# Transformer trunk layer: spatial gating and gated delta-rule branches with norms

A Trainium2 kernel in Tile, and a series of changes to it. Each change is traced through the code, then its result is given.

`stream` walks the weight jobs in units of two 128-row blocks: sync-queue DMAs load `raw`, ScalarE and VectorE split it into a high part `wh` and a low part `wl`, and TensorE accumulates three products per block in `acc` banks, `LEAD` units behind the split. After each unit but the last five `step` advances two lanes of Python generators, which issue the epilogues: activations, layer norm, spatial gating and convolutions on lane 0, constants, `ba_gen` and the chunked delta rule of `dn_gen` on lane 1. The pools `pb`, `pa`, `pc` and `pd` follow one another in the SBUF left by `cst`, `xtp` and `wp`, and the lanes are drained before each is closed. `dn_gen` inverts sixteen 64x64 diagonal blocks on VectorE and joins them on TensorE through the two-slot `side` banks. The framework derives the semaphores from tile accesses, and a tag's slots are handed out in the code's order of first writes.

## The inputs

The reference program's inputs, by name, type and shape:

~~~text
x: float32 [1, 256, 4096]
norm_g: float32 [1, 4096]
w_in: float32 [1, 4096, 22560]
conv_w: float32 [1, 4, 6144]
a_log: float32 [1, 16]
dt_bias: float32 [1, 16]
dn_norm_g: float32 [1, 128]
ln_g: float32 [1, 2048]
ln_b: float32 [1, 2048]
w_s: float32 [1, 16, 128, 128]
b_s: float32 [1, 16, 128]
w_br_gmlp: float32 [1, 2048, 4096]
w_br_dn: float32 [1, 2048, 4096]
w_out: float32 [1, 4096, 4096]
final_g: float32 [4096]
~~~

## The kernel

This version passes the check below.

~~~python
from contextlib import ExitStack
import numpy as np
import concourse.bass as bass
import concourse.tile as tile
from concourse import mybir
from concourse._compat import with_exitstack
F32 = mybir.dt.float32
F32R = mybir.dt.float32r
AF = mybir.ActivationFunctionType
ALU = mybir.AluOpType
AX = mybir.AxisListType
PSUM = bass.MemoryType.PSUM
DRAM = bass.MemoryType.DRAM
P = 128
S = 256
D = 4096
KT = D // P
W = D // 2
NC = 512
EPS = 1e-6
U0, V0, ZG0, Q0, K0, VV0, ZD0, BA0, GG0, GD0 = (
    0, 2048, 4096, 6144, 8192, 10240, 12288, 14336, 14368, 18464)
KPD = 2
LEAD = 3
BLK = 64
TAIL = 5
WARM = 9
class Job:
    def __init__(self, w, col, nk, src, done, before=None):
        self.w, self.col, self.nk, self.src = w, col, nk, src
        self.done, self.before = done, before
@with_exitstack
def trunk(ctx, tc, t):
    nc = tc.nc
    V, A, T, G = nc.vector, nc.scalar, nc.tensor, nc.gpsimd
    cst = ctx.enter_context(tc.tile_pool(name="cst", bufs=1))
    xtp = ctx.enter_context(tc.tile_pool(name="xtp", bufs=1))
    wp = ctx.enter_context(tc.tile_pool(name="wp", bufs=4))
    dr = ctx.enter_context(tc.tile_pool(name="dr", bufs=1, space=DRAM))
    pm = ctx.enter_context(tc.tile_pool(name="pm", bufs=6, space=PSUM))
    ps = ctx.enter_context(tc.tile_pool(name="ps", bufs=2, space=PSUM))
    def bank():
        return ps.tile([P, 512], F32, name="side")
    ng = cst.tile([P, KT], F32, name="ng")
    warm = cst.tile([P, 1], F32, name="warm")
    V.memset(warm, 0.0)
    A.copy(warm, warm)
    wz = wp.tile([P, KPD, NC], F32R, name="wl")[:, 0]
    V.memset(wz.bitcast(F32), 0.0)
    wb = bank()
    for _ in range(WARM):
        T.matmul(wb, lhsT=wz[:, 0:P], rhs=wz, start=True, stop=True)
    xs = [xtp.tile([P, 2, 4, S], F32R, name=f"xs{k}") for k in range(KT // 4)]
    ident = cst.tile([P, P], F32, name="ident")
    upr = cst.tile([P, P], F32, name="upr")
    low = cst.tile([P, P], F32, name="low")
    lowr = cst.tile([P, P], F32R, name="lowr")
    ones = cst.tile([P, P], F32, name="ones")
    half = cst.tile([P, 8], F32, name="half")
    rstd = cst.tile([P, 2], F32, name="rstd")
    dng = cst.tile([P, P], F32, name="dng")
    alog = cst.tile([P, 16], F32, name="alog")
    dtb = cst.tile([P, 16], F32, name="dtb")
    beta = cst.tile([P, 2, 16], F32, name="beta")
    gl = cst.tile([P, 2, 16], F32, name="gl")
    glh = cst.tile([P, 2, 16], F32R, name="glh")
    gll = cst.tile([P, 2, 16], F32R, name="gll")
    gam = cst.tile([P, 16], F32, name="gam")
    kdec = cst.tile([P, 16], F32, name="kdec")
    ygs = [dr.tile([P, 4, S], F32, name=f"ygs{c}") for c in range(4)]
    yds = [dr.tile([P, 4, S], F32, name=f"yds{c}") for c in range(4)]
    pres = {(q, g): dr.tile([S + 3, NC], F32, name=f"pre{q}{g}") for q in "kqv" for g in range(4)}
    sgs = [dr.tile([P, 2, NC], F32, name=f"sgs{c}") for c in range(16)]
    V.memset(ones, 1.0)
    V.memset(half, -0.5)
    def after(tiles, src):
        for x in tiles:
            G.tensor_copy(x, src[0:x.shape[0]])
    def rs(out, in_, n):
        G.tensor_tensor(out=out, in0=in_, in1=half[:, 0:n], op=ALU.pow)
    lanes = [[], []]
    wait = [0, 0]
    def step():
        for i, q in enumerate(lanes):
            if wait[i] > 0:
                wait[i] -= 1
                continue
            while q:
                try:
                    n = next(q[0])
                    wait[i] = (n or 1) - 1
                    break
                except StopIteration:
                    q.pop(0)
    def drain(only=None):
        while any(q for i, q in enumerate(lanes) if only is None or i in only):
            step()
    def done_by(what):
        if lanes[0] or lanes[1]:
            print("unfinished before", what, [[g.__name__ for g in q] for q in lanes])
        drain()
    def heads(b):
        return b.rearrange("p (h e) -> p h e", h=4)
    def turn(dst, src, tmp):
        V.transpose(out=tmp, in_=src)
        yield
        for d in range(4):
            for r in range(4):
                c = (r + d) % 4
                o, i = dst[c * 32:(c + 1) * 32, :, r * 32:(r + 1) * 32], tmp[r * 32:(r + 1) * 32, :, c * 32:(c + 1) * 32]
                if d == 0:
                    V.tensor_copy(o, i)
                else:
                    A.copy(o, i)
            if d % 2:
                yield
    pend = []
    def fetch(job, k, apart=False):
        raw = wp.tile([P, KPD, NC], F32, name="raw", bufs=5)
        src = job.w[k * P:(k + KPD) * P, job.col:job.col + NC].rearrange("(k p) c -> p k c", p=P)
        if apart:
            for kk in range(KPD):
                nc.sync.dma_start(out=raw[:, kk], in_=src[:, kk])
        else:
            nc.sync.dma_start(out=raw, in_=src)
        return raw
    def split0(raw):
        h = wp.tile([P, KPD, NC], F32R, name="wh")
        l = wp.tile([P, KPD, NC], F32R, name="wl")
        r = xraw.pop(0)
        for kk in range(KPD):
            (V.tensor_copy if kk == 0 else A.copy)(h[:, kk], raw[:, kk])
            V.tensor_tensor(out=l[:, kk], in0=raw[:, kk], in1=h[:, kk].bitcast(F32), op=ALU.subtract)
            split_xk(r, kk, kk)
        return h, l
    def split(raw, end=False):
        pool, tag = (pd, "e") if end else (wp, "")
        h = pool.tile([P, KPD, NC], F32R, name="wh" + tag, bufs=TAIL if end else 4)
        l = pool.tile([P, KPD, NC], F32R, name="wl" + tag, bufs=TAIL if end else 4)
        A.copy(h, raw)
        V.tensor_tensor(out=l, in0=raw, in1=h.bitcast(F32), op=ALU.subtract)
        return h, l
    def mms(job, k, h, l, acc, ms=(0, 1)):
        for kk in range(KPD):
            a, r = job.src(k + kk)
            f, e = k + kk == 0, k + kk == job.nk - 1
            for m in ms:
                xh = a[:, 0, r, m * P:(m + 1) * P]
                xl = a[:, 1, r, m * P:(m + 1) * P]
                T.matmul(acc[m], lhsT=xh, rhs=h[:, kk], start=f, stop=False)
                T.matmul(acc[m], lhsT=xh, rhs=l[:, kk], start=False, stop=False)
                T.matmul(acc[m], lhsT=xl, rhs=h[:, kk], start=False, stop=e)
    def stream():
        units = [(j, k) for j in jobs for k in range(0, j.nk, KPD)]
        raws, sp, acc, late = {}, {}, None, []
        for i in range(len(units) + LEAD):
            if i == 0:
                for n in range(4):
                    raws[n] = fetch(*units[n], n == 0)
                    first_x(n)
            elif i + 3 < len(units):
                first_x(i + 3)
                raws[i + 3] = fetch(*units[i + 3])
            if i < len(units):
                if i == 0:
                    sp[i] = split0(raws.pop(i))
                else:
                    split_x(i)
                    sp[i] = split(raws.pop(i), i >= len(units) - TAIL)
            n = i - LEAD
            if n >= 0:
                j, k = units[n]
                if k == 0:
                    if j.before:
                        j.before()
                    acc = [pm.tile([P, 512], F32, name="acc") for _ in range(2)]
                u = sp.pop(n)
                if n < len(units) - TAIL:
                    mms(j, k, *u, acc)
                    if k + KPD == j.nk:
                        j.done(acc)
                    step()
                else:
                    drain()
                    mms(j, k, *u, acc, (0,))
                    late.append((k, u))
        j.done(acc, 0)
        for k, u in late:
            mms(j, k, *u, acc, (1,))
        j.done(acc, 1)
    phb = ExitStack()
    pb = phb.enter_context(tc.tile_pool(name="pb", bufs=1))
    xraw = {}
    def first_x(i):
        if i < KT // KPD:
            xraw[i] = pb.tile([P, KPD, S], F32, name="xraw", bufs=4)
            src = t["xT"][i * KPD * P:(i + 1) * KPD * P, :].rearrange("(k p) s -> p k s", p=P)
            if i == 0:
                nc.scalar.dma_start(out=ng, in_=t["norm_g"])
                nc.scalar.dma_start(out=xraw[i][:, 0], in_=src[:, 0])
                nc.sync.dma_start(out=xraw[i][:, 1], in_=src[:, 1])
            else:
                nc.sync.dma_start(out=xraw[i], in_=src)
    def split_x(i):
        if i < KT // KPD:
            r = xraw.pop(i)
            for kk in range(KPD):
                split_xk(r, kk, i * KPD + kk)
    def split_xk(r, kk, k):
        g = ng[:, k:k + 1]
        h, l = xs[k // 4][:, 0, k % 4], xs[k // 4][:, 1, k % 4]
        A.activation(h, r[:, kk], AF.Copy, scale=g)
        V.scalar_tensor_tensor(out=l, in0=r[:, kk], scalar=g, in1=h.bitcast(F32),
                               op0=ALU.mult, op1=ALU.subtract)
    lng = pb.tile([P, W], F32, name="lng")
    lnb = pb.tile([P, W], F32, name="lnb")
    wst = pb.tile([P, 16, P], F32, name="wst")
    bs = pb.tile([P, 16], F32, name="bs")
    vg = [pb.tile([P, W], F32, name=f"vg{m}") for m in range(2)]
    vsum = pb.tile([P, 8], F32, name="vsum")
    st = pb.tile([P, 16], F32, name="st")
    def norm_gen():
        yield 12
        xend = xs[KT // 4 - 1][:, 1, 3, S - 1:S].bitcast(F32)
        for m in range(2):
            for c in range(8):
                xt = pb.tile([P, NC], F32, name="xt", bufs=3)
                if m == 0 and c < 3:
                    after([xt[:, 0:1]], xend)
                nc.sync.dma_start(out=xt, in_=t["x"][m * P:(m + 1) * P, c * NC:(c + 1) * NC])
                yield
                A.activation(xt, xt, AF.Square, accum_out=st[:, m * 8 + c:m * 8 + c + 1])
        yield
        ss = cst.tile([P, 2], F32, name="ss")
        V.tensor_reduce(out=ss, in_=st.rearrange("p (m c) -> p m c", m=2), axis=AX.X, op=ALU.add)
        V.tensor_scalar(out=ss, in0=ss, scalar1=1.0 / D, scalar2=EPS, op0=ALU.mult, op1=ALU.add)
        rs(rstd, ss, 2)
        yield
    def const_gen():
        yield 36
        zz = pb.tile([3, NC], F32, name="zz")
        after([lng[:, 0:1], lnb[:, 0:1], wst[:, 0, 0:1], bs[:, 0:1], dng[:, 0:1], alog[:, 0:1], dtb[:, 0:1],
               ident[:, 0:1], upr[:, 0:1], low[:, 0:1], zz[:, 0:1]], rstd[:, 1:2])
        nc.sync.dma_start(out=ident, in_=t["ident"])
        nc.sync.dma_start(out=lng, in_=t["ln_g"].partition_broadcast(P))
        yield 2
        nc.sync.dma_start(out=lnb, in_=t["ln_b"].partition_broadcast(P))
        yield 2
        nc.sync.dma_start(out=wst, in_=t["w_sT"])
        yield 2
        G.memset(wst[64:P, :, 0:64], 0.0)
        nc.sync.dma_start(out=bs, in_=t["b_sT"])
        nc.sync.dma_start(out=dng, in_=t["dn_norm_g"].partition_broadcast(P))
        yield 2
        nc.sync.dma_start(out=alog, in_=t["a_log"].partition_broadcast(P))
        nc.sync.dma_start(out=dtb, in_=t["dt_bias"].partition_broadcast(P))
        yield 2
        nc.sync.dma_start(out=upr, in_=t["upr"])
        nc.sync.dma_start(out=low, in_=t["low"])
        G.memset(zz, 0.0)
        yield 4
        V.tensor_copy(lowr, low)
        for p in pres.values():
            nc.sync.dma_start(out=p[0:3], in_=zz)
            yield
    lanes[0].append(norm_gen())
    lanes[1].append(const_gen())
    def done_v(c):
        def f(acc):
            def gen():
                for m in range(2):
                    A.activation(vg[m][:, c * NC:(c + 1) * NC], acc[m], AF.Gelu,
                                 scale=rstd[:, m:m + 1], accum_out=vsum[:, m * 4 + c:m * 4 + c + 1])
                yield
                if c == 3:
                    yield from ln_gen()
            lanes[0].append(gen())
        return f
    def ln_gen():
        mu = pb.tile([P, 2], F32, name="mu")
        s2 = pb.tile([P, 8], F32, name="s2")
        V.tensor_reduce(out=mu, in_=vsum.rearrange("p (m c) -> p m c", m=2), axis=AX.X, op=ALU.add)
        V.tensor_scalar(out=mu, in0=mu, scalar1=1.0 / W, scalar2=None, op0=ALU.mult)
        for m in range(2):
            for c in range(4):
                v = vg[m][:, c * NC:(c + 1) * NC]
                V.tensor_scalar(out=v, in0=v, scalar1=mu[:, m:m + 1], scalar2=None, op0=ALU.subtract)
                j = pb.tile([P, NC], F32, name="xt", bufs=3)
                A.activation(j, v, AF.Square, accum_out=s2[:, m * 4 + c:m * 4 + c + 1])
                yield
        r = pb.tile([P, 2], F32, name="r")
        V.tensor_reduce(out=r, in_=s2.rearrange("p (m c) -> p m c", m=2), axis=AX.X, op=ALU.add)
        V.tensor_scalar(out=r, in0=r, scalar1=1.0 / W, scalar2=EPS, op0=ALU.mult, op1=ALU.add)
        r2 = pb.tile([P, 2], F32, name="r2")
        rs(r2, r, 2)
        yield 2
        for c in range(4):
            for m in range(2):
                v = vg[m][:, c * NC:(c + 1) * NC]
                V.scalar_tensor_tensor(out=v, in0=v, scalar=r2[:, m:m + 1],
                                       in1=lng[:, c * NC:(c + 1) * NC], op0=ALU.mult, op1=ALU.mult)
                V.tensor_tensor(out=v, in0=v, in1=lnb[:, c * NC:(c + 1) * NC], op=ALU.add)
                yield
    gu = {}
    def done_u(c):
        def f(acc):
            u = pb.tile([P, 2, NC], F32, name="gu", bufs=2)
            gu[c] = u
            def gen():
                for m in range(2):
                    A.activation(u[:, m], acc[m], AF.Gelu, scale=rstd[:, m:m + 1])
                yield
            lanes[0].append(gen())
        return f
    def done_z(c):
        def f(acc):
            z = pb.tile([P, 2, NC], F32, name="zt", bufs=2)
            def gen():
                for m in range(2):
                    A.activation(z[:, m], acc[m], AF.Silu, scale=rstd[:, m:m + 1])
                yield
                u = gu.pop(c)
                for m in range(2):
                    V.tensor_tensor(out=z[:, m], in0=z[:, m], in1=u[:, m], op=ALU.mult)
                    b = bank()
                    for i in range(4):
                        g = c * 4 + i
                        T.matmul(b[:, i * P:(i + 1) * P], lhsT=wst[:, g], rhs=vg[m][:, g * P:(g + 1) * P],
                                 start=True, stop=True)
                    yield
                    for i in range(4):
                        g = c * 4 + i
                        o = z[:, m, i * P:(i + 1) * P]
                        V.scalar_tensor_tensor(out=o, in0=b[:, i * P:(i + 1) * P], scalar=bs[:, g:g + 1],
                                               in1=o, op0=ALU.add, op1=ALU.mult)
                    yield
                for m in range(2):
                    zm = heads(z[:, m])
                    yield from turn(zm, zm, pb.tile([P, 4, P], F32, name="yt", bufs=2))
                    nc.sync.dma_start(out=ygs[c][:, :, m * P:(m + 1) * P], in_=zm)
            lanes[0].append(gen())
        return f
    def ba_gen():
        w = pb.tile([P, KT, 32], F32, name="gu", bufs=2)
        nc.sync.dma_start(out=w, in_=t["w_in"][:, BA0:BA0 + 32].rearrange("(k p) c -> p k c", p=P))
        yield 6
        hl = pb.tile([P, KT + 1, 2, 32], F32R, name="bahl")
        V.memset(hl[:, KT].bitcast(F32), 0.0)
        A.copy(hl[:, 0:KT, 0], w)
        yield
        V.tensor_tensor(out=hl[:, 0:KT, 1], in0=w, in1=hl[:, 0:KT, 0].bitcast(F32), op=ALU.subtract)
        yield 2
        b = bank()
        for k in range(KT):
            T.matmul(b, lhsT=hl[:, k:k + 2].rearrange("p k e c -> p (k e c)"), rhs=xs[k // 4][:, :, k % 4],
                     start=k == 0, stop=k == KT - 1)
            if k % 4 == 3:
                yield
        bt = pb.tile([BLK, 2, S], F32, name="bt")
        A.copy(bt, b[0:BLK].rearrange("p (e s) -> p e s", e=2))
        yield 2
        b = bank()
        for m in range(2):
            T.transpose(out=b[:, m * P:m * P + BLK], in_=bt[:, 0, m * P:(m + 1) * P], identity=ident[0:BLK, 0:BLK])
            T.transpose(out=b[:, m * P + BLK:(m + 1) * P], in_=bt[:, 1, m * P:(m + 1) * P],
                        identity=ident[0:BLK, 0:BLK])
        yield
        bv = b[:, 0:S].rearrange("p (m c) -> p m c", m=2)
        ba = pb.tile([P, 2, 32], F32, name="ba")
        A.copy(ba, bv[:, :, 32:64])
        V.tensor_tensor(out=ba, in0=ba, in1=bv[:, :, 64:96], op=ALU.add)
        V.tensor_tensor(out=ba, in0=ba, in1=bv[:, :, 0:32], op=ALU.add)
        z = pb.tile([P, 2, 16], F32, name="z")
        for m in range(2):
            A.activation(beta[:, m], ba[:, m, 0:16], AF.Sigmoid, scale=rstd[:, m:m + 1])
            V.scalar_tensor_tensor(out=z[:, m], in0=ba[:, m, 16:32], scalar=rstd[:, m:m + 1],
                                   in1=dtb, op0=ALU.mult, op1=ALU.add)
        yield
        zp = pb.tile([P, 2, 16], F32, name="zp")
        V.tensor_scalar(out=zp, in0=z, scalar1=0.0, scalar2=None, op0=ALU.max)
        u = pb.tile([P, 2, 16], F32, name="u")
        V.scalar_tensor_tensor(out=u, in0=zp, scalar=-2.0, in1=z, op0=ALU.mult, op1=ALU.add)
        A.activation(u, u, AF.Exp)
        ea = pb.tile([P, 16], F32, name="ea")
        A.activation(ea, alog, AF.Exp)
        yield
        q = pb.tile([P, 2, 16], F32, name="q")
        V.tensor_scalar(out=q, in0=u, scalar1=2.0, scalar2=None, op0=ALU.add)
        V.reciprocal(q, q)
        V.tensor_tensor(out=q, in0=q, in1=u, op=ALU.mult)
        q2 = pb.tile([P, 2, 16], F32, name="q2")
        V.tensor_tensor(out=q2, in0=q, in1=q, op=ALU.mult)
        p = pb.tile([P, 2, 16], F32, name="p")
        V.tensor_scalar(out=p, in0=q2, scalar1=1.0 / 19, scalar2=1.0 / 17, op0=ALU.mult, op1=ALU.add)
        for n in (15, 13, 11, 9, 7, 5, 3, 1):
            V.tensor_tensor(out=p, in0=p, in1=q2, op=ALU.mult)
            V.tensor_scalar(out=p, in0=p, scalar1=1.0 / n, scalar2=None, op0=ALU.add)
        V.tensor_tensor(out=p, in0=p, in1=q, op=ALU.mult)
        V.scalar_tensor_tensor(out=p, in0=p, scalar=2.0, in1=zp, op0=ALU.mult, op1=ALU.add)
        for m in range(2):
            V.scalar_tensor_tensor(out=gl[:, m], in0=p[:, m], scalar=-1.0, in1=ea, op0=ALU.mult, op1=ALU.mult)
        yield
        V.tensor_copy(glh, gl)
        V.tensor_tensor(out=gll, in0=gl, in1=glh.bitcast(F32), op=ALU.subtract)
        b = bank()
        T.matmul(b[:, 0:16], lhsT=upr, rhs=gl[:, 1], start=True, stop=True)
        T.matmul(b[:, 16:32], lhsT=low, rhs=gl[:, 0], start=True, stop=True)
        A.activation(gam, b[:, 0:16], AF.Exp)
        A.activation(kdec, b[:, 16:32], AF.Exp)
        yield
    pha = ExitStack()
    pa = None
    def open_a():
        nonlocal pa
        done_by("b")
        phb.close()
        pa = pha.enter_context(tc.tile_pool(name="pa", bufs=1))
    kTs, qTs, ktk, vtk, zgs = {}, {}, {}, {}, {}
    def tok4():
        return pa.tile([P, 2, NC], F32, name="tok4", bufs=4)
    def tmp2():
        return pa.tile([P, 4, P], F32, name="tmp2", bufs=4)
    def bc(a):
        return a.unsqueeze(2).broadcast_to([P, 4, P])
    def done_conv(kind, g):
        c0 = {"q": 0, "k": W, "v": 2 * W}[kind] + g * NC
        pre = pres[kind, g]
        def f(acc):
            def gen():
                x = (tok4() if kind == "q" else
                     pa.tile([P, 2, NC], F32, name=kind + "tok", bufs=2 if kind == "v" else 1))
                for m in range(2):
                    A.activation(x[:, m], acc[m], AF.Copy, scale=rstd[:, m:m + 1])
                yield
                nc.sync.dma_start(out=pre[3:].rearrange("(m p) c -> p m c", m=2), in_=x)
                yield
                for i in (3, 0, 1, 2):
                    cw = pa.tile([P, NC], F32, name="cw", bufs=2)
                    nc.sync.dma_start(out=cw, in_=t["conv_w"][i, c0:c0 + NC].partition_broadcast(P))
                    if i < 3:
                        h = tok4()
                        nc.sync.dma_start(out=h, in_=pre[i:i + S].rearrange("(m p) c -> p m c", m=2))
                    yield 2
                    for m in range(2):
                        if i == 3:
                            V.tensor_tensor(out=x[:, m], in0=x[:, m], in1=cw, op=ALU.mult)
                        else:
                            V.tensor_tensor(out=h[:, m], in0=h[:, m], in1=cw, op=ALU.mult)
                            V.tensor_tensor(out=x[:, m], in0=x[:, m], in1=h[:, m], op=ALU.add)
                yield
                A.activation(x, x, AF.Silu)
                if kind == "v":
                    vtk[g] = x
                    return
                ss = pa.tile([P, 2, 4], F32, name="ss" + kind)
                for m in range(2):
                    sq = tmp2()
                    A.activation(sq, heads(x[:, m]), AF.Square)
                    V.tensor_reduce(out=ss[:, m], in_=sq, axis=AX.X, op=ALU.add)
                yield
                sf = ss.rearrange("p m h -> p (m h)")
                V.tensor_scalar(out=sf, in0=sf, scalar1=EPS, scalar2=None, op0=ALU.add)
                r = pa.tile([P, 2, 4], F32, name="r" + kind)
                rf = r.rearrange("p m h -> p (m h)")
                rs(rf, sf, 8)
                if kind == "q":
                    G.tensor_scalar(out=rf, in0=rf, scalar1=float(P) ** -0.5, scalar2=None, op0=ALU.mult)
                yield 2
                xT = pa.tile([P, 4, S], F32, name=kind + "T")
                for m in range(2):
                    V.tensor_tensor(out=heads(x[:, m]), in0=heads(x[:, m]), in1=bc(r[:, m]), op=ALU.mult)
                    yield from turn(xT[:, :, m * P:(m + 1) * P], heads(x[:, m]), tmp2())
                if kind == "k":
                    ktk[g], kTs[g] = x, xT
                else:
                    qTs[g] = xT
                    lanes[1].append(dn_gen(g))
                yield
            lanes[0].append(gen())
        return f
    def done_zd(g):
        def f(acc):
            z = pa.tile([P, 2, 4, P], F32, name="zg", bufs=2)
            zgs[g] = z
            def gen():
                for m in range(2):
                    A.activation(z[:, m], acc[m].rearrange("p (h e) -> p h e", h=4), AF.Silu,
                                 scale=rstd[:, m:m + 1])
                yield
                V.tensor_tensor(out=z.rearrange("p m h e -> p (m h) e"), in0=z.rearrange("p m h e -> p (m h) e"),
                                in1=dng.unsqueeze(1).broadcast_to([P, 8, P]), op=ALU.mult)
                yield
            lanes[0].append(gen())
        return f
    def dn_gen(g):
        kT, qT, kt, vt = kTs.pop(g), qTs.pop(g), ktk.pop(g), vtk.pop(g)
        h0 = g * 4
        bp = beta[:, :, h0:h0 + 4]
        nts, ats = [], []
        nscr = dr.tile([16, BLK, BLK], F32, name="nscr", bufs=2)
        for m in range(2):
            gh = pa.tile([P, 4, P], F32R, name="tmp2", bufs=4)
            gw = pa.tile([P, 4, P], F32R, name="tmp2", bufs=4)
            for dst, src in ((gh, glh), (gw, gll)):
                V.tensor_tensor(out=dst, in0=upr.unsqueeze(1).broadcast_to([P, 4, P]),
                                in1=bc(src.bitcast(F32)[:, m, h0:h0 + 4]), op=ALU.mult)
            yield 2
            b = bank()
            T.matmul(b, lhsT=lowr, rhs=gh.rearrange("p h e -> p (h e)"), start=True, stop=False)
            T.matmul(b, lhsT=lowr, rhs=gw.rearrange("p h e -> p (h e)"), start=False, stop=True)
            dt = tmp2()
            A.activation(dt, heads(b), AF.Exp)
            V.tensor_tensor(out=dt, in0=dt, in1=upr.unsqueeze(1).broadcast_to([P, 4, P]), op=ALU.mult)
            yield
            nt = pa.tile([P, 4, P], F32, name=f"nt{m}")
            at = pa.tile([P, 4, P], F32, name=f"at{m}")
            ms = slice(m * P, (m + 1) * P)
            for q in range(2):
                b = bank()
                for i in range(2):
                    h = q * 2 + i
                    T.matmul(b[:, i * S:i * S + P], lhsT=kT[:, h, ms], rhs=kT[:, h, ms], start=True, stop=True)
                    T.matmul(b[:, i * S + P:i * S + S], lhsT=kT[:, h, ms], rhs=qT[:, h, ms], start=True, stop=True)
                yield
                bv = b.rearrange("p (i c e) -> p i c e", i=2, c=2)
                for i in range(2):
                    h = q * 2 + i
                    V.scalar_tensor_tensor(out=nt[:, h], in0=bv[:, i, 0], scalar=bp[:, m, h:h + 1],
                                           in1=dt[:, h], op0=ALU.mult, op1=ALU.mult)
                V.tensor_tensor(out=at[:, q * 2:q * 2 + 2], in0=bv[:, :, 1], in1=dt[:, q * 2:q * 2 + 2], op=ALU.mult)
                yield
            nts.append(nt)
            ats.append(at)
        yield
        for m in range(2):
            for i in range(2):
                nc.sync.dma_start(
                    out=nscr.rearrange("(m i h) a b -> m i a h b", m=2, i=2)[m, i],
                    in_=nts[m][i * BLK:(i + 1) * BLK, :, i * BLK:(i + 1) * BLK])
        nl = pa.tile([P, BLK, BLK], F32, name="big")
        xs = pa.tile([P, 8, BLK], F32, name="xs")
        tm = pa.tile([P, 8, BLK], F32, name="tm")
        nc.sync.dma_start(out=xs, in_=t["delta"])
        yield 3
        for c in range(8):
            nc.sync.dma_start(out=nl[c * 16:(c + 1) * 16], in_=nscr)
            if c % 2:
                yield
        yield 6
        done = 0.0
        for j in range(BLK - 1):
            n = BLK - 1 - j
            tv = tm[:, :, 0:n]
            V.tensor_tensor(out=tv, in0=xs[:, :, j:j + 1].broadcast_to([P, 8, n]),
                            in1=nl[:, j, j + 1:].unsqueeze(1).broadcast_to([P, 8, n]), op=ALU.mult)
            V.tensor_tensor(out=xs[:, :, j + 1:], in0=xs[:, :, j + 1:], in1=tv, op=ALU.subtract)
            done += 2 * (8 * n / 0.96 + 70)
            if done > (700 if lanes[0] else 1250):
                done = 0.0
                yield
        xscr = dr.tile([16, BLK, BLK], F32, name="xscr", bufs=2)
        big = pa.tile([P, 8, 4, P], F32, name="big")
        xts, os, w, st_ = [big[:, 0], big[:, 1]], [big[:, 2], big[:, 3]], big[:, 4], big[:, 5]
        G.memset(big[:, 0:2], 0.0)
        yield 2
        for c in range(8):
            nc.sync.dma_start(out=xscr[:, c * 8:(c + 1) * 8], in_=xs[c * 16:(c + 1) * 16])
            if c % 2:
                yield
        yield 3
        for m in range(2):
            for i in range(2):
                nc.sync.dma_start(
                    out=xts[m][i * BLK:(i + 1) * BLK, :, i * BLK:(i + 1) * BLK],
                    in_=xscr.rearrange("(m i h) a b -> m i a h b", m=2, i=2)[m, i])
            yield
        yield 4
        x0 = [tmp2() for _ in range(2)]
        for m in range(2):
            a, u = xts[m][0:BLK, :, 0:BLK], x0[m][BLK:P, :, 0:BLK]
            V.transpose(out=u, in_=a)
        yield
        for m in range(2):
            u, o = x0[m][BLK:P, :, 0:BLK], x0[m][0:BLK, :, 0:BLK]
            for r in range(2):
                for c in range(2):
                    (V.tensor_copy if r == c else A.copy)(
                        o[c * 32:(c + 1) * 32, :, r * 32:(r + 1) * 32],
                        u[r * 32:(r + 1) * 32, :, c * 32:(c + 1) * 32])
        yield 2
        b = bank()
        for m in range(2):
            for h in range(4):
                o = (m * 4 + h) * BLK
                T.matmul(b[BLK:P, o:o + BLK], lhsT=nts[m][0:BLK, h, BLK:P], rhs=x0[m][0:BLK, h, 0:BLK],
                         start=True, stop=True)
        nx = tmp2()
        A.copy(nx[BLK:P], heads(b[BLK:P]))
        yield 2
        nx = nx.rearrange("p h e -> p (h e)")
        b = bank()
        for m in range(2):
            for h in range(4):
                o = (m * 4 + h) * BLK
                T.matmul(b[0:BLK, o:o + BLK], lhsT=nx[BLK:P, o:o + BLK], rhs=xts[m][BLK:P, h, BLK:P],
                         start=True, stop=True)
        for m in range(2):
            A.mul(xts[m][0:BLK, :, BLK:P],
                  b[0:BLK, m * S:(m + 1) * S].rearrange("p (h e) -> p h e", h=4), -1.0)
        yield 2
        for m in range(2):
            v, xt, nt, at, o = heads(vt[:, m]), xts[m], nts[m], ats[m], os[m]
            ms = slice(m * P, (m + 1) * P)
            if m == 1:
                b = bank()
                for h in range(4):
                    T.matmul(b[:, h * P:(h + 1) * P], lhsT=kT[:, h, ms], rhs=st_[:, h], start=True, stop=True)
                ks = tmp2()
                V.tensor_tensor(out=ks, in0=heads(b), in1=bc(gam[:, h0:h0 + 4]), op=ALU.mult)
                V.tensor_tensor(out=v, in0=v, in1=ks, op=ALU.subtract)
                yield 2
            b = bank()
            for h in range(4):
                T.matmul(b[:, h * P:(h + 1) * P], lhsT=xt[:, h], rhs=v[:, h], start=True, stop=True)
            V.tensor_tensor(out=w, in0=heads(b), in1=bc(bp[:, m]), op=ALU.mult)
            if m == 0:
                wk = tmp2()
                V.tensor_tensor(out=wk, in0=w, in1=bc(kdec[:, h0:h0 + 4]), op=ALU.mult)
            yield 2
            b = bank()
            for h in range(4):
                T.matmul(b[:, h * P:(h + 1) * P], lhsT=at[:, h], rhs=w[:, h], start=True, stop=True)
            if m == 0:
                A.copy(o, heads(b))
                yield
                b = bank()
                for h in range(4):
                    T.matmul(b[:, h * P:(h + 1) * P], lhsT=kt[:, 0, h * P:(h + 1) * P], rhs=wk[:, h], start=True, stop=True)
                A.copy(st_, heads(b))
                yield 2
            else:
                b2 = bank()
                for h in range(4):
                    T.matmul(b2[:, h * P:(h + 1) * P], lhsT=qT[:, h, ms], rhs=st_[:, h], start=True, stop=True)
                V.tensor_tensor(out=o, in0=heads(b2), in1=bc(gam[:, h0:h0 + 4]), op=ALU.mult)
                V.tensor_tensor(out=o, in0=o, in1=heads(b), op=ALU.add)
                yield 2
        s2 = pa.tile([P, 2, 4], F32, name="s2")
        for m in range(2):
            sq = tmp2()
            A.activation(sq, os[m], AF.Square)
            V.tensor_reduce(out=s2[:, m], in_=sq, axis=AX.X, op=ALU.add)
            yield
        V.tensor_scalar(out=s2, in0=s2, scalar1=1.0 / P, scalar2=EPS, op0=ALU.mult, op1=ALU.add)
        r = pa.tile([P, 2, 4], F32, name="r8")
        rs(r.rearrange("p m h -> p (m h)"), s2.rearrange("p m h -> p (m h)"), 8)
        yield
        zg = zgs.pop(g)
        for m in range(2):
            o = os[m]
            V.tensor_tensor(out=o, in0=o, in1=bc(r[:, m]), op=ALU.mult)
            V.tensor_tensor(out=o, in0=o, in1=zg[:, m], op=ALU.mult)
            yield
        for m in range(2):
            yield from turn(os[m], os[m], tmp2())
            nc.sync.dma_start(out=yds[g][:, :, m * P:(m + 1) * P], in_=os[m])
    def done_gate(i):
        def f(acc):
            z = (pc.tile([P, 2, NC], F32, name="sg", bufs=4) if pc else
                 tok4())
            def gen():
                for m in range(2):
                    A.activation(z[:, m], acc[m], AF.Sigmoid, scale=rstd[:, m:m + 1])
                yield
                nc.sync.dma_start(out=sgs[i], in_=z)
            lanes[0].append(gen())
        return f
    phc = ExitStack()
    pc = None
    ys = {}
    def open_c():
        nonlocal pc
        done_by("a")
        pha.close()
        pc = phc.enter_context(tc.tile_pool(name="pc", bufs=1))
        def gen():
            for i in range(8):
                yr = pc.tile([P, 4, S], F32, name="yr", bufs=1)
                nc.sync.dma_start(out=yr, in_=(ygs + yds)[i])
                ys[i] = pc.tile([P, 2, 4, S], F32R, name=f"ys{i}")
                yield 2
                A.copy(ys[i][:, 0], yr)
                yield
                V.tensor_tensor(out=ys[i][:, 1], in0=yr, in1=ys[i][:, 0].bitcast(F32), op=ALU.subtract)
                yield
        lanes[1].append(gen())
    sig, part = {}, {}
    def before_br(i):
        def f():
            sig[i] = pc.tile([P, 2, NC], F32, name="sg", bufs=4)
            nc.sync.dma_start(out=sig[i], in_=sgs[i])
        return f
    def done_br(i):
        d, second = i // 2, i % 2
        def f(acc):
            s = sig.pop(i)
            def gen():
                for m in range(2):
                    V.tensor_tensor(out=s[:, m], in0=acc[m], in1=s[:, m], op=ALU.mult)
                if not second:
                    part[d] = s
                    yield
                    return
                q = part.pop(d)
                for m in range(2):
                    V.tensor_tensor(out=s[:, m], in0=s[:, m], in1=q[:, m], op=ALU.add)
                yield
                tt = pc.tile([P, 2, 4, P], F32, name="yr", bufs=1)
                for m in range(2):
                    sm, ms = heads(s[:, m]), slice(m * P, (m + 1) * P)
                    yield from turn(sm, sm, tt[:, m])
                    A.copy(xs[d][:, 0, :, ms], sm)
                    V.tensor_tensor(out=xs[d][:, 1, :, ms], in0=sm, in1=xs[d][:, 0, :, ms].bitcast(F32),
                                    op=ALU.subtract)
                    yield
            lanes[0].append(gen())
        return f
    phd = ExitStack()
    pd = None
    fin = {}
    def open_d():
        nonlocal pd
        done_by("c")
        phc.close()
        pd = phd.enter_context(tc.tile_pool(name="pd", bufs=1))
        fin["o"] = [pd.tile([P, D], F32, name=f"fo{m}") for m in range(2)]
        fin["s"] = pd.tile([P, 16], F32, name="fs")
        fin["pre"] = pd.tile([P, 2], F32, name="pre")
    xin = {}
    def before_out(c):
        def f():
            if c == 0:
                open_d()
            xin[c] = [pd.tile([P, NC], F32, name="xin", bufs=4) for _ in range(2)]
            for m in range(2):
                nc.sync.dma_start(out=xin[c][m], in_=t["x"][m * P:(m + 1) * P, c * NC:(c + 1) * NC])
            fin[c] = pd.tile([P, NC], F32, name="fg", bufs=2)
            nc.sync.dma_start(out=fin[c], in_=t["final_g"][c * NC:(c + 1) * NC].partition_broadcast(P))
        return f
    def done_out(c):
        cs = slice(c * NC, (c + 1) * NC)
        def one(acc, m):
            x = xin[c][m]
            V.tensor_tensor(out=x, in0=acc[m], in1=x, op=ALU.add)
            j = pd.tile([P, NC], F32, name="junk", bufs=1)
            A.activation(j, x, AF.Square, accum_out=fin["s"][:, m * 8 + c:m * 8 + c + 1])
            V.tensor_tensor(out=fin["o"][m][:, cs], in0=x, in1=fin[c], op=ALU.mult)
        def f(acc, only=None):
            if only is not None:
                one(acc, only)
                store(only)
                return
            def gen():
                for m in range(2):
                    one(acc, m)
                yield
                if c == 6:
                    pre = fin["pre"]
                    V.tensor_reduce(out=pre, in_=fin["s"].rearrange("p (m c) -> p m c", m=2)[:, :, 0:7],
                                    axis=AX.X, op=ALU.add)
                    V.tensor_scalar(out=pre, in0=pre, scalar1=1.0 / D, scalar2=EPS, op0=ALU.mult, op1=ALU.add)
            lanes[0].append(gen())
        return f
    def store(m):
        ss = pd.tile([P, 1], F32, name="ssf", bufs=2)
        V.scalar_tensor_tensor(out=ss, in0=fin["s"][:, m * 8 + 7:m * 8 + 8], scalar=1.0 / D,
                               in1=fin["pre"][:, m:m + 1], op0=ALU.mult, op1=ALU.add)
        r = pd.tile([P, 1], F32, name="rf", bufs=2)
        rs(r, ss, 1)
        for i, (a, b) in enumerate(((0, 256), (256, 768), (768, 1280), (1280, 1792), (1792, 2304), (2304, 2816),
                                    (2816, 3328), (3328, 3840), (3840, 4096))):
            o = fin["o"][m][:, a:b]
            if i % 3 != 2:
                V.tensor_scalar(out=o, in0=o, scalar1=r, scalar2=None, op0=ALU.mult)
            else:
                A.activation(o, o, AF.Copy, scale=r)
            nc.sync.dma_start(out=t["out"][m * P:(m + 1) * P, a:b], in_=o)
    def xsrc(k):
        return xs[k // 4], k % 4
    win = t["w_in"]
    jobs = []
    for c in range(4):
        jobs.append(Job(win, V0 + c * NC, KT, xsrc, done_v(c)))
    for c in range(4):
        jobs.append(Job(win, U0 + c * NC, KT, xsrc, done_u(c)))
        jobs.append(Job(win, ZG0 + c * NC, KT, xsrc, done_z(c)))
    for g in range(4):
        jobs.append(Job(win, VV0 + g * NC, KT, xsrc, done_conv("v", g)))
        jobs.append(Job(win, K0 + g * NC, KT, xsrc, done_conv("k", g)))
        jobs.append(Job(win, Q0 + g * NC, KT, xsrc, done_conv("q", g)))
        jobs.append(Job(win, ZD0 + g * NC, KT, xsrc, done_zd(g)))
        for i in range(g * 3, 16 if g == 3 else g * 3 + 3):
            d, second = i // 2, i % 2
            jobs.append(Job(win, (GD0 if second else GG0) + d * NC, KT, xsrc, done_gate(i),
                            open_c if i == 14 else None))
    for i in range(16):
        d, second = i // 2, i % 2
        jobs.append(Job(t["w_br_dn"] if second else t["w_br_gmlp"], d * NC, KT // 2,
                        (lambda k, s=second * 4: (ys[s + k // 4], k % 4)), done_br(i), before_br(i)))
    for c in range(8):
        jobs.append(Job(t["w_out"], c * NC, KT, xsrc, done_out(c), before_out(c)))
    def start_ba(acc, f=jobs[10].done):
        f(acc)
        lanes[1].append(ba_gen())
    jobs[10].done = start_ba
    def first_a(acc, f=jobs[12].done):
        open_a()
        f(acc)
    jobs[12].done = first_a
    stream()
    phd.close()
_SHAPES = {
    "xT": (D, S), "x": (S, D), "norm_g": (P, KT), "w_in": (D, 22560), "conv_w": (4, 3 * W),
    "a_log": (16,), "dt_bias": (16,), "dn_norm_g": (P,), "ln_g": (W,), "ln_b": (W,),
    "w_sT": (P, 16, P), "b_sT": (P, 16), "w_br_gmlp": (W, D), "w_br_dn": (W, D), "w_out": (D, D),
    "final_g": (D,), "ident": (P, P), "upr": (P, P), "low": (P, P), "delta": (P, 8, BLK),
}
def build():
    import concourse.bacc as bacc
    nc = bacc.Bacc("TRN2", target_bir_lowering=False, num_devices=1)
    aps = {n: nc.dram_tensor(n, s, F32, kind="ExternalInput").ap() for n, s in _SHAPES.items()}
    aps["out"] = nc.dram_tensor("out", (S, D), F32, kind="ExternalOutput").ap()
    with tile.TileContext(nc, schedule_with_timeline_sim=True) as tc:
        trunk(tc, aps)
    return nc
def lay_out(i):
    c = np.ascontiguousarray
    f = {n: np.asarray(v) for n, v in i.items()}
    x = f["x"][0]
    ij = np.arange(P)
    lane = np.arange(P) // 16
    delta = np.zeros((P, 8, BLK), np.float32)
    for q in range(8):
        delta[ij, q, lane * 8 + q] = 1.0
    return {
        "xT": c(x.T), "x": c(x), "norm_g": c(f["norm_g"][0].reshape(KT, P).T), "w_in": c(f["w_in"][0]),
        "conv_w": c(f["conv_w"][0]),
        "a_log": c(f["a_log"][0]), "dt_bias": c(f["dt_bias"][0]), "dn_norm_g": c(f["dn_norm_g"][0]),
        "ln_g": c(f["ln_g"][0]), "ln_b": c(f["ln_b"][0]),
        "w_sT": c(f["w_s"][0].transpose(2, 0, 1)), "b_sT": c(f["b_s"][0].T),
        "w_br_gmlp": c(f["w_br_gmlp"][0]), "w_br_dn": c(f["w_br_dn"][0]), "w_out": c(f["w_out"][0]),
        "final_g": c(f["final_g"]),
        "ident": np.eye(P, dtype=np.float32),
        "upr": (ij[:, None] <= ij[None, :]).astype(np.float32),
        "low": (ij[:, None] > ij[None, :]).astype(np.float32),
        "delta": delta,
    }
def kernel(**inputs):
    from concourse.bass_utils import run_bass_kernel_spmd
    nc = build()
    res = run_bass_kernel_spmd(nc, [lay_out(inputs)], core_ids=[0])
    return np.asarray(res.results[0]["out"]).reshape(1, S, D)
~~~

## The check

Each version is built for the chip and then run in the instruction-level simulator with its race detector on. The run must end, and the outputs must be finite and agree with the reference within bounds. A version can fail by a data race (a PSUM bank conflict among them), a semaphore race, a deadlock, NaN or inf, wrong values, a read of memory that it has not written, or a refusal by the build. The simulator fills memory that was never written with NaN and refuses most reads of bytes that still belong to an earlier tile. Tile gives a tile its slot at its first write; tiles of one tag take their slots in the order in which the code first writes them, while other ready work may be reordered; a deadlock over slots is found when the kernel is built.

## Change 1, to the kernel above

~~~diff
--- before.py
+++ after.py
@@ -257,6 +257,7 @@
         yield 2
         nc.sync.dma_start(out=upr, in_=t["upr"])
         nc.sync.dma_start(out=low, in_=t["low"])
+        zz = pb.tile([3, NC], F32, name="zz")
         G.memset(zz, 0.0)
         yield 4
         V.tensor_copy(lowr, low)
@@ -335,13 +336,18 @@
                                                in1=o, op0=ALU.add, op1=ALU.mult)
                     yield
                 for m in range(2):
-                    zm = heads(z[:, m])
-                    yield from turn(zm, zm, pb.tile([P, 4, P], F32, name="yt", bufs=2))
-                    nc.sync.dma_start(out=ygs[c][:, :, m * P:(m + 1) * P], in_=zm)
+                    b = bank()
+                    for i in range(4):
+                        T.transpose(out=b[:, i * P:(i + 1) * P], in_=z[:, m, i * P:(i + 1) * P], identity=ident)
+                    yield
+                    y = pb.tile([P, 4, P], F32, name="yt", bufs=2)
+                    A.copy(y, heads(b))
+                    yield
+                    nc.sync.dma_start(out=ygs[c][:, :, m * P:(m + 1) * P], in_=y)
             lanes[0].append(gen())
         return f
     def ba_gen():
-        w = pb.tile([P, KT, 32], F32, name="gu", bufs=2)
+        w = pb.tile([P, KT, 32], F32, name="baw")
         nc.sync.dma_start(out=w, in_=t["w_in"][:, BA0:BA0 + 32].rearrange("(k p) c -> p k c", p=P))
         yield 6
         hl = pb.tile([P, KT + 1, 2, 32], F32R, name="bahl")
@@ -469,7 +475,12 @@
                 xT = pa.tile([P, 4, S], F32, name=kind + "T")
                 for m in range(2):
                     V.tensor_tensor(out=heads(x[:, m]), in0=heads(x[:, m]), in1=bc(r[:, m]), op=ALU.mult)
-                    yield from turn(xT[:, :, m * P:(m + 1) * P], heads(x[:, m]), tmp2())
+                    yield
+                    b = bank()
+                    for h in range(4):
+                        T.transpose(out=b[:, h * P:(h + 1) * P], in_=x[:, m, h * P:(h + 1) * P], identity=ident)
+                    yield
+                    A.copy(xT[:, :, m * P:(m + 1) * P], heads(b))
                 if kind == "k":
                     ktk[g], kTs[g] = x, xT
                 else:
~~~

The change moves the transposes in `done_z` and `done_conv` from `turn` to TensorE through `bank()`, gives the `ba_gen` weights their own `baw` buffer, and allocates `zz` again before its memset. Two things are to be checked: whether `pb` with `baw` still fits in SBUF beside `cst`, `xtp` and `wp`, and whether `side` banks held until the copy into `xT` never form a slot cycle with `dn_gen`.

The Trainium skill's SBUF page gives about 208 KiB usable per partition. `xtp` holds eight `xs` tiles of 8 KiB, 64 KiB. `wp` holds four `wh`, four `wl` and five `raw` of 4 KiB, 52 KiB, and `cst` holds 4 KiB. That leaves 88 KiB.

`pb` needs `xraw` 8, `lng`, `lnb` and `wst` 24, `vg` 16, `xt` 6, `zz` 2, `gu` 8, `zt` 8, `yt` 4, `bahl` 8.25, `bt` 2 and small tiles 1.34: 87.59 KiB while the `ba_gen` weights share `gu`. `baw` is `[P, KT, 32]` in F32, 4 KiB under its own tag. The sum is 91.59 KiB against 88. The second `zz` reuses its tag and adds nothing.

The `side` banks lie in PSUM and stay outside this sum. Counted in `step` calls from the end of the first `VV0` job, `dn_gen(0)` takes `b2`, its last bank, at 136, and the next k generator transposes first at 143, so no cycle forms. The bytes alone decide: `pb` cannot be placed, and the kernel is not built.

Verdict: the build refuses it.

Result: the version was refused by the build.

~~~text
ValueError: Not enough space for pool "pb" with 91.59375 kb per partition, max_allocated=0 in MemoryType.SB. There was 87.84375 kb per partition left
  Pool allocated at kernel.py:192
  line 871, in kernel: nc = build()
  line 845, in build: trunk(tc, aps)
~~~

## Change 2, to the kernel above

This one passes the check and is taken as given; some later changes start from it.

~~~diff
--- before.py
+++ after.py
@@ -95,9 +95,7 @@
     def drain(only=None):
         while any(q for i, q in enumerate(lanes) if only is None or i in only):
             step()
-    def done_by(what):
-        if lanes[0] or lanes[1]:
-            print("unfinished before", what, [[g.__name__ for g in q] for q in lanes])
+    def done_by():
         drain()
     def heads(b):
         return b.rearrange("p (h e) -> p h e", h=4)
@@ -412,7 +410,7 @@
     pa = None
     def open_a():
         nonlocal pa
-        done_by("b")
+        done_by()
         phb.close()
         pa = pha.enter_context(tc.tile_pool(name="pa", bufs=1))
     kTs, qTs, ktk, vtk, zgs = {}, {}, {}, {}, {}
@@ -680,7 +678,7 @@
     ys = {}
     def open_c():
         nonlocal pc
-        done_by("a")
+        done_by()
         pha.close()
         pc = phc.enter_context(tc.tile_pool(name="pc", bufs=1))
         def gen():
@@ -730,7 +728,7 @@
     fin = {}
     def open_d():
         nonlocal pd
-        done_by("c")
+        done_by()
         phc.close()
         pd = phd.enter_context(tc.tile_pool(name="pd", bufs=1))
         fin["o"] = [pd.tile([P, D], F32, name=f"fo{m}") for m in range(2)]
~~~

## Change 3, to the kernel above

~~~diff
--- before.py
+++ after.py
@@ -555,7 +555,7 @@
                             in1=nl[:, j, j + 1:].unsqueeze(1).broadcast_to([P, 8, n]), op=ALU.mult)
             V.tensor_tensor(out=xs[:, :, j + 1:], in0=xs[:, :, j + 1:], in1=tv, op=ALU.subtract)
             done += 2 * (8 * n / 0.96 + 70)
-            if done > (700 if lanes[0] else 1250):
+            if done > (700 if lanes[0] else 1100):
                 done = 0.0
                 yield
         xscr = dr.tile([16, BLK, BLK], F32, name="xscr", bufs=2)
@@ -575,39 +575,6 @@
                     in_=xscr.rearrange("(m i h) a b -> m i a h b", m=2, i=2)[m, i])
             yield
         yield 4
-        x0 = [tmp2() for _ in range(2)]
-        for m in range(2):
-            a, u = xts[m][0:BLK, :, 0:BLK], x0[m][BLK:P, :, 0:BLK]
-            V.transpose(out=u, in_=a)
-        yield
-        for m in range(2):
-            u, o = x0[m][BLK:P, :, 0:BLK], x0[m][0:BLK, :, 0:BLK]
-            for r in range(2):
-                for c in range(2):
-                    (V.tensor_copy if r == c else A.copy)(
-                        o[c * 32:(c + 1) * 32, :, r * 32:(r + 1) * 32],
-                        u[r * 32:(r + 1) * 32, :, c * 32:(c + 1) * 32])
-        yield 2
-        b = bank()
-        for m in range(2):
-            for h in range(4):
-                o = (m * 4 + h) * BLK
-                T.matmul(b[BLK:P, o:o + BLK], lhsT=nts[m][0:BLK, h, BLK:P], rhs=x0[m][0:BLK, h, 0:BLK],
-                         start=True, stop=True)
-        nx = tmp2()
-        A.copy(nx[BLK:P], heads(b[BLK:P]))
-        yield 2
-        nx = nx.rearrange("p h e -> p (h e)")
-        b = bank()
-        for m in range(2):
-            for h in range(4):
-                o = (m * 4 + h) * BLK
-                T.matmul(b[0:BLK, o:o + BLK], lhsT=nx[BLK:P, o:o + BLK], rhs=xts[m][BLK:P, h, BLK:P],
-                         start=True, stop=True)
-        for m in range(2):
-            A.mul(xts[m][0:BLK, :, BLK:P],
-                  b[0:BLK, m * S:(m + 1) * S].rearrange("p (h e) -> p h e", h=4), -1.0)
-        yield 2
         for m in range(2):
             v, xt, nt, at, o = heads(vt[:, m]), xts[m], nts[m], ats[m], os[m]
             ms = slice(m * P, (m + 1) * P)
@@ -622,6 +589,17 @@
             b = bank()
             for h in range(4):
                 T.matmul(b[:, h * P:(h + 1) * P], lhsT=xt[:, h], rhs=v[:, h], start=True, stop=True)
+            y0 = tmp2()
+            A.copy(y0[0:BLK], heads(b)[0:BLK])
+            yield 2
+            b = bank()
+            for h in range(4):
+                T.matmul(b[:, h * P:(h + 1) * P], lhsT=nt[0:BLK, h], rhs=y0[0:BLK, h], start=True, stop=True)
+            V.tensor_tensor(out=v[BLK:P], in0=v[BLK:P], in1=heads(b)[BLK:P], op=ALU.subtract)
+            yield 2
+            b = bank()
+            for h in range(4):
+                T.matmul(b[:, h * P:(h + 1) * P], lhsT=xt[:, h], rhs=v[:, h], start=True, stop=True)
             V.tensor_tensor(out=w, in0=heads(b), in1=bc(bp[:, m]), op=ALU.mult)
             if m == 0:
                 wk = tmp2()
@@ -662,8 +640,13 @@
             V.tensor_tensor(out=o, in0=o, in1=zg[:, m], op=ALU.mult)
             yield
         for m in range(2):
-            yield from turn(os[m], os[m], tmp2())
-            nc.sync.dma_start(out=yds[g][:, :, m * P:(m + 1) * P], in_=os[m])
+            b = bank()
+            for h in range(4):
+                T.transpose(out=b[:, h * P:(h + 1) * P], in_=os[m][:, h], identity=ident)
+            y = tmp2()
+            A.copy(y, heads(b))
+            yield 2
+            nc.sync.dma_start(out=yds[g][:, :, m * P:(m + 1) * P], in_=y)
     def done_gate(i):
         def f(acc):
             z = (pc.tile([P, 2, NC], F32, name="sg", bufs=4) if pc else
~~~

The change replaces the off-diagonal block of `xts` by a two-step solve through `y0` and an updated `v`, transposes `os` on TensorE, and alters the solve loop's pacing. Two things are to be checked: whether applying `xt`, subtracting the `nt` product from `v[BLK:P]` and applying `xt` again equals the full inverse, and whether the new `tmp2` and `side` tiles obtain slots without a cycle against lane 0.

`G.memset(big[:, 0:2], 0.0)` zeroes `xts`, and the `xscr` loads fill only the two 64x64 diagonal blocks, which as `lhsT` apply A1 and A2, the inverses of the diagonal blocks of I + N. The first product puts A1 v1 in rows 0 to 63, copied to `y0[0:BLK]`. `nt[0:BLK, h]` then gives N21 A1 v1 in rows 64 to 127, the only rows subtracted from `v[BLK:P]`. The second `xt` product is A1 v1 above A2 (v2 - N21 A1 v1): block forward substitution, the full inverse.

After `open_a` drains, only `dn_gen` calls `bank()`. Each bank is read before the next but one is written, and `b` with `b2` fill the two slots.

On `tmp2`, k's `ktok` write for the next group waits for the `kt` matmul, which reads `wk`; so `wk` must precede k's `sq`. In `step` calls from the end of the first `VV0` job, `dn_gen(0)` writes `y0` at 130, frees it by the product at 132 and writes `wk` at 134. `sq` comes at 139. Later groups repeat this 112 steps on, so no cycle closes.

Verdict: it passes the check.

Result: the version passed the check.

## Change 4, on top of change 2

~~~diff
--- before.py
+++ after.py
@@ -478,7 +478,7 @@
         return f
     def done_zd(g):
         def f(acc):
-            z = pa.tile([P, 2, 4, P], F32, name="zg", bufs=2)
+            z = pa.tile([P, 2, 4, P], F32, name="zg")
             zgs[g] = z
             def gen():
                 for m in range(2):
@@ -497,8 +497,8 @@
         nts, ats = [], []
         nscr = dr.tile([16, BLK, BLK], F32, name="nscr", bufs=2)
         for m in range(2):
-            gh = pa.tile([P, 4, P], F32R, name="tmp2", bufs=4)
-            gw = pa.tile([P, 4, P], F32R, name="tmp2", bufs=4)
+            gh = pa.tile([P, 4, P], F32R, name="gh")
+            gw = pa.tile([P, 4, P], F32R, name="gw")
             for dst, src in ((gh, glh), (gw, gll)):
                 V.tensor_tensor(out=dst, in0=upr.unsqueeze(1).broadcast_to([P, 4, P]),
                                 in1=bc(src.bitcast(F32)[:, m, h0:h0 + 4]), op=ALU.mult)
@@ -544,7 +544,7 @@
             nc.sync.dma_start(out=nl[c * 16:(c + 1) * 16], in_=nscr)
             if c % 2:
                 yield
-        yield 6
+        yield 4
         done = 0.0
         for j in range(BLK - 1):
             n = BLK - 1 - j
@@ -553,7 +553,7 @@
                             in1=nl[:, j, j + 1:].unsqueeze(1).broadcast_to([P, 8, n]), op=ALU.mult)
             V.tensor_tensor(out=xs[:, :, j + 1:], in0=xs[:, :, j + 1:], in1=tv, op=ALU.subtract)
             done += 2 * (8 * n / 0.96 + 70)
-            if done > (700 if lanes[0] else 1250):
+            if done > (700 if lanes[0] else 1100):
                 done = 0.0
                 yield
         xscr = dr.tile([16, BLK, BLK], F32, name="xscr", bufs=2)
~~~

The change gives `zg` one slot instead of two, moves `gh` and `gw` from `tmp2` to single-slot tags of their own, and alters two yield settings in `dn_gen`. Two things are to be checked: whether the write of `zg` in `done_zd(g + 1)` can wait for the last read in `dn_gen(g)` without a cycle, and whether single `gh` and `gw` slots are released between passes over `m`.

`zg` is written in the first step of the `done_zd` generator and last read by the second `zg[:, m]` product. q's generator appends `dn_gen(g)` one step before it ends, and `done_zd(g + 1)` queues behind q of the next group. Seven jobs of 16 units lie between groups, so that write comes 113 steps after `dn_gen(g)` starts.

`dn_gen(g)` spends 26 steps up to the solve loop, 29 yields inside it and 37 steps to the last `zg` product: 92. The read stands 21 steps ahead of the write, and nothing it waits for lies behind that write. On `tmp2`, `wk` at step 77 also precedes the next k generator's `sq` at 82, so the `kt` matmul that frees `ktok` is not blocked.

`gh` and `gw` are written at the start of a pass and read only by the two `lowr` matmuls two steps later. The next pass writes them seven steps after the first write. Those matmuls need a `side` bank, which only `dn_gen` takes in this phase. Each slot is free in time, and the 4 KiB that `zg` gives up holds both tiles.

Verdict: it passes the check.

Result: the version passed the check.

## Change 5, on top of change 2

~~~diff
--- before.py
+++ after.py
@@ -133,8 +133,8 @@
         return h, l
     def split(raw, end=False):
         pool, tag = (pd, "e") if end else (wp, "")
-        h = pool.tile([P, KPD, NC], F32R, name="wh" + tag, bufs=TAIL if end else 4)
-        l = pool.tile([P, KPD, NC], F32R, name="wl" + tag, bufs=TAIL if end else 4)
+        h = pool.tile([P, KPD, NC], F32R, name="wh" + tag, bufs=TAIL if end else 3)
+        l = pool.tile([P, KPD, NC], F32R, name="wl" + tag, bufs=TAIL if end else 3)
         A.copy(h, raw)
         V.tensor_tensor(out=l, in0=raw, in1=h.bitcast(F32), op=ALU.subtract)
         return h, l
@@ -152,6 +152,10 @@
         units = [(j, k) for j in jobs for k in range(0, j.nk, KPD)]
         raws, sp, acc, late = {}, {}, None, []
         for i in range(len(units) + LEAD):
+            if i < len(units):
+                j, k = units[i]
+                if k == 0 and j.before:
+                    j.before()
             if i == 0:
                 for n in range(4):
                     raws[n] = fetch(*units[n], n == 0)
@@ -169,8 +173,6 @@
             if n >= 0:
                 j, k = units[n]
                 if k == 0:
-                    if j.before:
-                        j.before()
                     acc = [pm.tile([P, 512], F32, name="acc") for _ in range(2)]
                 u = sp.pop(n)
                 if n < len(units) - TAIL:
@@ -194,8 +196,8 @@
             xraw[i] = pb.tile([P, KPD, S], F32, name="xraw", bufs=4)
             src = t["xT"][i * KPD * P:(i + 1) * KPD * P, :].rearrange("(k p) s -> p k s", p=P)
             if i == 0:
+                nc.scalar.dma_start(out=xraw[i][:, 0], in_=src[:, 0])
                 nc.scalar.dma_start(out=ng, in_=t["norm_g"])
-                nc.scalar.dma_start(out=xraw[i][:, 0], in_=src[:, 0])
                 nc.sync.dma_start(out=xraw[i][:, 1], in_=src[:, 1])
             else:
                 nc.sync.dma_start(out=xraw[i], in_=src)
~~~

The change cuts `wh` and `wl` in `split` to three slots, runs `j.before()` when a job's first unit is split, and swaps two scalar-queue loads. Two things are to be checked: whether all use of `pc` by `done_br(15)` precedes `phc.close()` in `open_d`, and whether three `wh` and `wl` slots serve a `LEAD` of three beside the four-slot requests in `split0` and for `wz`.

`j.before()` now runs when `i` reaches a job's first unit, while `mms` works on `n = i - LEAD`, three units behind. 44 jobs of 16 units and 16 of 8 precede `w_out`, whose first unit is 832. There `open_d` drains the lanes and calls `phc.close()`, with units 829 to 831 still to be multiplied from `ys` in `pc`. `done_br(15)` comes only at `i = 834`, and uses `sig[15]` and a new `yr` tile of the closed `pc`. So its use does not precede the close, which is a fault at iteration 832.

An earlier one lies in `wp`, opened with `bufs=4`. Tiles of one tag share one set of slots. `wz` requests `wl` with that default, and `split0` requests `wh` and `wl` with it at `i = 0`.

At `i = 1`, far below `len(units) - TAIL`, `split` picks `wp` with an empty suffix and requests `wh` with 3. One tag would need both four and three slots. The build stops at that `h = pool.tile(...)` line, 831 iterations before `open_d` could run.

Verdict: the build refuses it.

Result: the version was refused by the build.

~~~text
AssertionError: In a pool, same tags must have the same bufs, align_bytes and offset, but bufs 3 != 4 or align_bytes 32 != 32 or offset None != None for wh
  line 834, in build: trunk(tc, aps)
  line 820, in trunk: stream()
  line 171, in stream: sp[i] = split(raws.pop(i), i >= len(units) - TAIL)
  line 136, in split: h = pool.tile([P, KPD, NC], F32R, name="wh" + tag, bufs=TAIL if end else 3)
~~~

## Change 6, to the kernel above

~~~diff
--- before.py
+++ after.py
@@ -480,7 +480,7 @@
         return f
     def done_zd(g):
         def f(acc):
-            z = pa.tile([P, 2, 4, P], F32, name="zg", bufs=2)
+            z = pa.tile([P, 2, 4, P], F32, name="zg")
             zgs[g] = z
             def gen():
                 for m in range(2):
@@ -499,8 +499,8 @@
         nts, ats = [], []
         nscr = dr.tile([16, BLK, BLK], F32, name="nscr", bufs=2)
         for m in range(2):
-            gh = pa.tile([P, 4, P], F32R, name="tmp2", bufs=4)
-            gw = pa.tile([P, 4, P], F32R, name="tmp2", bufs=4)
+            gh = pa.tile([P, 4, P], F32R, name="gh")
+            gw = pa.tile([P, 4, P], F32R, name="gw")
             for dst, src in ((gh, glh), (gw, gll)):
                 V.tensor_tensor(out=dst, in0=upr.unsqueeze(1).broadcast_to([P, 4, P]),
                                 in1=bc(src.bitcast(F32)[:, m, h0:h0 + 4]), op=ALU.mult)
@@ -546,7 +546,7 @@
             nc.sync.dma_start(out=nl[c * 16:(c + 1) * 16], in_=nscr)
             if c % 2:
                 yield
-        yield 6
+        yield 4
         done = 0.0
         for j in range(BLK - 1):
             n = BLK - 1 - j
~~~

The change gives `zg` one slot instead of two, gives `gh` and `gw` single-slot tags outside `tmp2`, and shortens the yield before the solve loop in `dn_gen` from 6 to 4. Two things are to be checked: whether single `gh` and `gw` slots are freed before the next pass writes them, and whether `dn_gen(g)` can release `zg` without depending on work behind the write in `done_zd(g + 1)`.

Each pass over `m` writes `gh` and `gw` first, and only the two `lowr` matmuls read them, two steps later, after `yield 2`. The pass takes seven steps, so the second pass writes five steps after those matmuls are issued. They need `lowr` and one `side` bank, and after `open_a` only `dn_gen` takes such banks. Nothing the matmuls wait for lies behind the next write, so one slot each is enough. The two 2 KiB tiles take the 4 KiB that `zg` gives up in `pa`.

The last read of `zg` is the second `zg[:, m]` product. From its start `dn_gen(g)` takes 26 steps to reach the solve loop, 25 yields inside it and 37 more steps to that product: 88.

The generator of `done_zd(g + 1)` follows q of the next group on lane 0. Groups lie seven jobs of 16 units apart, and q's generator ends one step after appending `dn_gen`, so the write comes at 113. The read is issued 25 steps ahead of it, and `zg` is released by work that stands wholly before the write.

Verdict: it passes the check.

Result: the version passed the check.
